# A change to a kernel

A Trainium2 kernel in Tile. Each change is traced through the code before it is run; then its result is given, and at the end why.

## The inputs

From the reference program:

~~~python
D_MODEL = 1024
BATCH = 1
SEQ = 512
DEPTH = 2
MIX_HALF = D_MODEL // 2
GMLP_GROUPS = 4
GMLP_DIM = MIX_HALF // GMLP_GROUPS
GMLP_CHUNK = 128
HGRN_HEADS = 4
HGRN_DK = 128
HGRN_DV = MIX_HALF // HGRN_HEADS
HGRN_CHUNK = 32
A_WIDTH = GMLP_GROUPS * GMLP_DIM
B_KWIDTH = HGRN_HEADS * HGRN_DK
B_VWIDTH = HGRN_HEADS * HGRN_DV
MIX_SPLITS = (A_WIDTH, A_WIDTH, B_KWIDTH, B_KWIDTH, B_VWIDTH, B_VWIDTH)
MIX_IN = 2 * A_WIDTH + 2 * B_KWIDTH + 2 * B_VWIDTH
MIX_OUT = A_WIDTH + B_VWIDTH
RWKV_HEAD = 64
RWKV_HEADS = D_MODEL // RWKV_HEAD
RWKV_DECAY_LORA = 64
RWKV_AAA_LORA = 64
RWKV_GATE_LORA = 128
D_FF = ((8 * D_MODEL // 3 + 127) // 128) * 128
N_EXPERTS = 8
TOP_K = 2
D_FF_EXPERT = D_FF // 2
N_EVEN = (DEPTH + 1) // 2
N_ODD = DEPTH // 2
RMS_EPS = 1e-6
LN_EPS = 1e-5
GN_EPS = 64e-5
F32 = jnp.float32
kernel_name = 'hybrid_gmlp_hgrn2_rwkv7_moe'
_first_inputs = setup_inputs
_narrow_inputs = setup_inputs
~~~

The reference program's inputs, by name, type and shape:

~~~text
x: float32 [1, 512, 1024]
norm_mix_g: float32 [2, 1024]
norm_ffn_g: float32 [2, 1024]
norm_out_g: float32 [1024]
mix_w_in: float32 [1, 1024, 3072]
mix_w_out: float32 [1, 1024, 1024]
gmlp_norm_g: float32 [1, 4, 128]
gmlp_w_s: float32 [1, 4, 128, 128]
gmlp_b_s: float32 [1, 4, 128]
hgrn_lb_logits: float32 [2, 512]
hgrn_onorm_g: float32 [1, 128]
ffn_w_gate: float32 [1, 1024, 2816]
ffn_w_up: float32 [1, 1024, 2816]
ffn_w_down: float32 [1, 2816, 1024]
rwkv_mix: float32 [1, 6, 1024]
rwkv_w_r: float32 [1, 1024, 1024]
rwkv_w_k: float32 [1, 1024, 1024]
rwkv_w_v: float32 [1, 1024, 1024]
rwkv_w_o: float32 [1, 1024, 1024]
rwkv_w0: float32 [1, 1024]
rwkv_w1: float32 [1, 1024, 64]
rwkv_w2: float32 [1, 64, 1024]
rwkv_a0: float32 [1, 1024]
rwkv_a1: float32 [1, 1024, 64]
rwkv_a2: float32 [1, 64, 1024]
rwkv_g1: float32 [1, 1024, 128]
rwkv_g2: float32 [1, 128, 1024]
rwkv_k_k: float32 [1, 1024]
rwkv_k_a: float32 [1, 1024]
rwkv_r_k: float32 [1, 16, 64]
rwkv_ln_g: float32 [1, 1024]
rwkv_ln_b: float32 [1, 1024]
moe_router: float32 [1, 1024, 8]
moe_router_b: float32 [1, 8]
moe_w_gate: float32 [1, 8, 1024, 1408]
moe_w_up: float32 [1, 8, 1024, 1408]
moe_w_down: float32 [1, 8, 1408, 1024]
~~~

## The kernel

This version passes the check below. Parts that the changes do not touch are left out, as marked.

~~~python
from contextlib import ExitStack
import numpy as np
import concourse.bass as bass
import concourse.tile as tile
from concourse import mybir
F32 = mybir.dt.float32
F32R = mybir.dt.float32r
F16 = mybir.dt.float16
BF16 = mybir.dt.bfloat16
U32 = mybir.dt.uint32
I32 = mybir.dt.int32
AF = mybir.ActivationFunctionType
OP = mybir.AluOpType
PS = bass.MemoryType.PSUM
T = 512
D = 1024
KD = D // 128
NTT = T // 128
C = 64
NCH = T // C
# ... lines 21 to 34 left out
def lay_out(i):
# ... lines 36 to 55 left out
    o["w_k"] = _ws(i["rwkv_w_k"][0])
    o["w_rk"] = i["rwkv_w_r"][0].reshape(KD, 128, D)
    o["w_vk"] = i["rwkv_w_v"][0].reshape(KD // 2, 2, 128, 2, 512).transpose(3, 0, 2, 1, 4)
# ... lines 59 to 82 left out
class Trunk:
    def __init__(self, ctx, tc, I):
        self.ctx, self.tc, self.nc, self.I = ctx, tc, tc.nc, I
        nc = self.nc
        self.consts = ctx.enter_context(tc.tile_pool(name="consts", bufs=1))
        self.wp = ctx.enter_context(tc.tile_pool(name="weights", bufs=3))
# ... lines 89 to 122 left out
        self.indr = c.tile([128, KD, 2], F32, name="indr")
        nc.vector.tensor_mul(self.indr, self.ind2[:, None, :].to_broadcast([128, KD, 2]),
                             self.vec[:, VEC["r_k"], None].to_broadcast([128, KD, 2]))
        self.bon = c.tile([128, NTT, 16], F32, name="bon")
        self.eps_gn = c.tile([128, 1], F32, name="eps_gn")
        nc.gpsimd.memset(self.eps_gn, 64e-5)
        nc.scalar.activation(self.bon[:, 0, 0:1], self.eps6, AF.Copy)
    def load_h(self, pool, src):
        self.hp = pool
        self.h = [pool.tile([128, T], F32, name=f"h{k}", bufs=1) for k in range(KD)]
        for k in range(KD):
            (self.nc.sync if k % 2 else self.nc.scalar).dma_start(self.h[k], src[k])
    def v(self, name, j=0):
        s = VEC[name]
        return self.vec[:, s.start + j:s.start + j + 1]
    def ps(self):
        return self.psp.tile([128, 512], F32, name="ps")
    def t(self):
        return self.tmp.tile([128, T], F32, name="tmp", bufs=5)
    def raw_w(self, src):
        kt, m = src.shape[1], src.shape[2]
        raw = self.wp.tile([128, 1024], F32, name="wraw", bufs=3)[:, :kt * m]
        self.nc.sync.dma_start(raw, src.rearrange("p k c -> p (k c)"))
        return raw
    def weight(self, src):
        return self.split_w(self.raw_w(src), src.shape[1])
    def split_w(self, raw, kt):
        nc = self.nc
        n = raw.shape[1]
        hi = self.wp.tile([128, 1024], F32R, name="whi", bufs=2)[:, :n]
        lo = self.wp.tile([128, 1024], F32R, name="wlo", bufs=2)[:, :n]
        nc.scalar.activation(hi, raw, AF.Copy)
        nc.vector.tensor_sub(lo, raw, hi.bitcast(F32))
        return hi.rearrange("p (k c) -> p k c", k=kt), lo.rearrange("p (k c) -> p k c", k=kt)
    def split(self, pool, src, name, bufs):
        nc = self.nc
        hi, lo = (pool.tile([128, T], F32R, name=name, bufs=2 * bufs) for _ in range(2))
        nc.scalar.activation(hi, src, AF.Copy)
        nc.vector.tensor_sub(lo, src, hi.bitcast(F32))
        return hi, lo
    def mm_w(self, ps, w, x, k0, ktot, order=None):
        nc = self.nc
        hi, lo = w
        for m, j in enumerate(order or range(hi.shape[1])):
            k = k0 + m
# ... lines 168 to 174 stand in the diff
        for b in range(nb):
            hi, lo = self.weight(src[b])
            for j in range(nk):
                k = b * nk + j
                xh, xl = x[k]
                for i, ps in enumerate(pss):
                    s = slice(i * 128, (i + 1) * 128)
                    nc.tensor.matmul(ps, xh[:, s], hi[:, j], start=(k == 0), stop=False)
                    nc.tensor.matmul(ps, xh[:, s], lo[:, j], start=False, stop=False)
                    nc.tensor.matmul(ps, xl[:, s], hi[:, j], start=False, stop=(k == nb * nk - 1))
    def square(self, parts, k):
        sq = self.t()
        self.nc.scalar.activation(sq, self.h[k], AF.Square)
        if k:
            self.nc.gpsimd.tensor_add(sq, sq, parts.pop())
        parts.append(sq)
    def rms_stats(self, parts):
        nc = self.nc
        ps = self.ps()
        for i in range(NTT):
            nc.tensor.matmul(ps[:, i:i + 1], parts[0][:, i * 128:(i + 1) * 128], self.mean_col, start=True, stop=True)
        return self.rsqrt(ps[:, :NTT], self.eps6, "rms")
    def rsqrt(self, ms, eps, name):
        nc = self.nc
        n = ms.shape[1]
        s = self.small.tile([128, n], F32, name=name + "s")
        nc.scalar.activation(s, ms, AF.Sqrt, bias=eps[:, 0:1])
        r = self.small.tile([128, n], F32, name=name + "r")
        nc.vector.reciprocal(r, s)
        return r
    def bcast_rows(self, r, out=None):
        nc = self.nc
        rh = self.small.tile([128, NTT], F32R, name="rh")
        nc.vector.tensor_copy(rh, r)
        rl = self.small.tile([128, NTT], F32, name="rl")
        nc.vector.tensor_sub(rl, r, rh.bitcast(F32))
        ps = self.ps()
        for m, z in enumerate((rh.bitcast(F32), rl)):
            d = self.tmp.tile([128, T], F32R, name="tmp", bufs=5)
            for i in range(NTT):
                nc.vector.tensor_scalar(d[:, i * 128:(i + 1) * 128], self.ident, z[:, i:i + 1], None, op0=OP.mult)
            nc.tensor.matmul(ps, self.ones_r, d, start=(m == 0), stop=(m == 1))
        if out is None:
            out = self.hp.tile([128, T + 1], F32, name="rB", bufs=1)[:, 1:]
        nc.scalar.activation(out, ps, AF.Copy)
        return out
    def scaled(self, gname, k, pair):
        hi, lo = pair
        g = self.v(gname, k)
        self.nc.scalar.activation(hi, self.h[k], AF.Copy, scale=g)
        self.nc.vector.scalar_tensor_tensor(lo, self.h[k], g, hi.bitcast(F32), op0=OP.mult, op1=OP.subtract)
        return hi, lo
    def next_pair(self):
        return [self.xgp.tile([128, T + 1], F32R, name="xg", bufs=2 * KD) for _ in range(2)]
    def even_mixer(self):
        nc, tc, I = self.nc, self.tc, self.I
        with ExitStack() as ctx:
# ... lines 232 to 234 left out
            for k in range(KD):
                xg.append(self.scaled("g_mix0", k, [p.tile([128, T], F32R, name="xg", bufs=2 * KD) for _ in range(2)]))
# ... lines 237 to 239 left out
            for hh in range(4):
                pfs.append(self.ps())
                self.mm_w(pfs[hh], self.weight(I["w_f"][hh]) if hh else first, xg, 0, KD)
# ... lines 243 to 268 left out
            scanm = p.tile([128, NCH, C], F32, name="scanm")
# ... lines 270 to 277 left out
            for hh in range(4):
# ... lines 279 to 282 left out
                kk = p.tile([128, NCH, C], F32, name="kk", bufs=4)
                nc.vector.tensor_scalar(kk, f.rearrange("p (c s) -> p c s", c=NCH), -1.0, 1.0, op0=OP.mult, op1=OP.add)
# ... lines 285 to 287 left out
                b3 = b.rearrange("p (c s) -> p c s", c=NCH)
                bc = self.t()
                bc3 = bc.rearrange("p (c s) -> p c s", c=NCH)
                nc.vector.tensor_sub(bc3, b3, b3[:, :, C // 2 - 1:C // 2].to_broadcast([128, NCH, C]))
                ro = p.tile([128, NCH], F32, name="rho", bufs=4)
                nc.vector.tensor_add(ro[:, :NCH - 1], bc3[:, :NCH - 1, C - 1], b3[:, 1:, C // 2 - 1])
                nc.scalar.activation(ro[:, :NCH - 1], ro[:, :NCH - 1], AF.Exp)
                en = self.t()
                nc.scalar.activation(en, bc, AF.Exp, scale=-1.0)
                ep = p.tile([128, NCH, C], F32, name="ep", bufs=4)
                nc.scalar.activation(ep, bc3, AF.Exp)
                nc.vector.tensor_mul(kk, kk, en.rearrange("p (c s) -> p c s", c=NCH))
                k2 = p.tile([128, NCH - 1, C], F32, name="ks", bufs=4)
                nc.vector.tensor_mul(k2, kk[:, :NCH - 1], ro[:, :NCH - 1, None].to_broadcast([128, NCH - 1, C]))
                qd.append(ep)
                kd.append(kk)
                ks.append(k2)
                rho.append(ro)
            for hh in range(4):
                pq = self.ps()
                self.mm_w(pq, self.weight(I["w_q"][hh]), xg, 0, KD)
                q = self.t()
                nc.vector.tensor_mul(q, pq, rB)
                nc.scalar.activation(q, q, AF.Silu)
                nc.vector.tensor_mul(qd[hh], qd[hh], q.rearrange("p (c s) -> p c s", c=NCH))
            pi = [self.ps() for _ in range(NTT)]
            self.mm_x(pi, I["w_i"], xg)
            vi = []
            for i in range(NTT):
                t = p.tile([128, 512], F32, name="tm", bufs=9)
                nc.scalar.activation(t, pi[i], AF.Copy, scale=r[:, i:i + 1])
                vi.append(t)
            sm = []
            for hp in range(2):
# ... lines 322 to 324 left out
                for a in range(2):
                    for c in range(NCH):
# ... lines 327 to 332 left out
            for hh in range(4):
# ... lines 334 to 340 left out
                kst.append(kt)
            po = [self.ps() for _ in range(NTT)]
            R = [None] * 4
            us = []
            def unit_u(g):
                pu = self.ps()
                self.mm_w(pu, self.weight(I["w_u"][g]), xg, 0, KD)
# ... lines 348 to 350 left out
                us.append(u)
            for c in range(NCH):
# ... lines 353 to 355 left out
                if c < NCH - 1:
                    pinc = self.ps()
                for hh in range(4):
# ... lines 359 to 364 left out
                    if c < NCH - 1:
# ... lines 366 to 376 left out
            for i in range(NTT):
# ... lines 378 to 382 left out
                oz.append(o)
# ... lines 384 to 390 left out
            pv = [self.ps() for _ in range(NTT)]
            self.mm_x(pv, I["w_v"], xg)
            vn = []
            mv = p.tile([128, NTT * 4, 2], F32, name="mv", bufs=1)
            for i in range(NTT):
                t = p.tile([128, 512], F32, name="tm", bufs=9)
                nc.scalar.activation(t, pv[i], AF.Gelu_apprx_tanh, scale=r[:, i:i + 1])
                for g in range(4):
                    st = p.tile([128, 6], F32, name="bn", bufs=4)
                    nc.vector.bn_stats(st, t[:, g * 128:(g + 1) * 128])
                    nc.vector.bn_aggr(mv[:, i * 4 + g], st)
                vn.append(t)
# ... lines 403 to 409 left out
            for hh in range(4):
                pz = self.ps()
                self.mm_w(pz, self.weight(I["w_z"][hh]), xg, 0, KD)
# ... lines 413 to 432 left out
            for n in range(KD):
                ps = self.ps()
                self.mm_w(ps, self.weight(I["w_mo"][n]), y, 0, KD, (4, 5, 6, 7, 0, 1, 2, 3))
                nc.vector.tensor_add(self.h[n], self.h[n], ps)
                self.ahead("g_ffn0", n, 0)
    def ahead(self, gname, n, o):
# ... lines 439 to 441 left out
        self.xw.append(self.next_pair())
# ... lines 443 to 445 left out
        self.xg.append([z[:, o:o + T] for z in self.xw[n]])
        self.scaled(gname, n, self.xg[n])
        self.square(self.parts, n)
    def dense_ffn(self):
        nc, tc, I = self.nc, self.tc, self.I
        with ExitStack() as ctx:
# ... lines 452 to 454 left out
            def gate_up(n):
                pg, pu = self.ps(), self.ps()
                self.mm_w(pg, self.weight(I["ffn_g"][n]), xg, 0, KD)
                if n == 0:
                    self.r = self.rms_stats(self.parts)
                self.mm_w(pu, self.weight(I["ffn_u"][n]), xg, 0, KD)
# ... lines 461 to 463 left out
            first.append(gate_up(1))
            for n in range(22):
# ... lines 466 to 472 left out
                y.append(self.split(p, u, "y", 22))
            for n in range(KD):
                ps = self.ps()
                for k0, k1 in ((0, 8), (8, 16), (16, 22)):
                    self.mm_w(ps, self.weight(I["ffn_d"][n, :, k0:k1]), y, k0, 22)
                nc.vector.tensor_add(self.h[n], self.h[n], ps)
                self.ahead("g_mix1", n, 1)
    def rwkv(self, hpool):
        nc, tc, I = self.nc, self.tc, self.I
        NH = 2
        self.ht_d = tc.dram_tile([NTT, 128, D], F32, name="ht_d")
        v_d = tc.dram_tile([T, D], F32, name="v_d")
        kbt_d = tc.dram_tile([NCH, NH, 128, 512], F32, name="kbt_d")
        L, Rt = "left", "right"
        pool = lambda st, name, side: st.enter_context(tc.tile_pool(name=name, bufs=1, side=side, reuse_waits="tile"))
        DEC = float(np.exp(-0.5))
        omm, omka, msk, eps_gn = self.omm, self.omka, self.msk, self.eps_gn
        s_xs, s_xn, s_kb, s_ca, s_xk = (ExitStack() for _ in range(5))
# ... lines 491 to 507 left out
        def keep_rows(i):
            for b in range(2):
# ... lines 510 to 512 left out
                t = xkp.tile([128, T + 1], F32R, name="xk", bufs=16).bitcast(F32)[:, :T]
# ... lines 514 to 518 left out
        def hidden_mm(ws, prev):
            ps = []
            for prev in (prev,):
                hi, lo = ws[prev]
                p_ = self.ps()
                o = 1 - prev
                for k in range(KD):
                    xh, xl = hg[k]
                    nc.tensor.matmul(p_, hi[:, k], xh[:, o:o + T], start=(k == 0), stop=False)
                    nc.tensor.matmul(p_, hi[:, k], xl[:, o:o + T], start=False, stop=False)
                    nc.tensor.matmul(p_, lo[:, k], xh[:, o:o + T], start=False, stop=(k == KD - 1))
                ps.append(p_)
            return ps
        def hidden(ps):
            ts = []
            for prev in (0, 1):
                t = self.t()
                nc.vector.tensor_mul(t, ps[prev], rB[:, 1 - prev:1 - prev + T])
                ts.append(t)
# ... lines 538 to 554 left out
        scanm = cap.tile([128, NCH, C], F32, name="scanm")
        nc.gpsimd.memset(scanm, 1.0)
        nc.gpsimd.memset(scanm[:, :, 0:1], 0.0)
        xkp = pool(s_xk, "xk", Rt)
        xn = []
        for k in range(KD):
# ... lines 561 to 563 left out
            xn.append(t)
# ... lines 565 to 575 left out
        def mixed(i, k, pair):
            t = self.t()
            if i == 3:
                nc.scalar.activation(t, xn[k][:, :T], AF.Copy, scale=self.v("mix", i * 8 + k))
            else:
                nc.vector.tensor_scalar(t, xn[k][:, :T], self.v("mix", i * 8 + k), None, op0=OP.mult)
            x = self.t()
            nc.vector.scalar_tensor_tensor(x, xn[k][:, 1:], omm[:, i * 8 + k:i * 8 + k + 1], t,
                                           op0=OP.mult, op1=OP.add)
            hi, lo = pair
            nc.scalar.activation(hi, x, AF.Copy)
            nc.gpsimd.tensor_sub(lo, x, hi.bitcast(F32))
            return hi, lo
        def stream(i, k):
            return mixed(i, k, xs())
        cum = [cap.tile([128, T], F32, name="cum", bufs=KD) for _ in range(KD)]
        al = {n: cap.tile([128, T], F32, name="al", bufs=KD) for n in range(KD)}
        ahead = stream(0, 0)
        hi2, lo2 = self.weight(I["wa2"])
        for n in range(KD):
            for q, dst, b in ((0, cum, "w0"), (1, al, "a0")):
                s = slice(64 * q, 64 * q + 64)
                p_ = self.ps()
                nc.tensor.matmul(p_, hi2[s, n], wa[0][s], start=True, stop=False)
                nc.tensor.matmul(p_, hi2[s, n], wa[1][s], start=False, stop=False)
                nc.tensor.matmul(p_, lo2[s, n], wa[0][s], start=False, stop=True)
                last = nc.scalar.activation(dst[n], p_, AF.Sigmoid, bias=self.v(b, n))
            nc.vector.tensor_tensor_scan(cum[n], scanm.rearrange("p c s -> p (c s)"), cum[n], 0.0, OP.mult, OP.add)
        t = hidden(h2)
        nc.scalar.activation(t, t, AF.Sigmoid)
        dual = self.consts.tile([128, 2 * T], F32R, name="dual")
        gh = [dual[:, :T], dual[:, T:]]
        nc.scalar.activation(gh[0], t, AF.Copy)
        nc.vector.tensor_sub(gh[1], t, gh[0].bitcast(F32))
        for i in range(NTT):
            keep_rows(i)
        hpool.close()
        s_r = ExitStack()
        rp = pool(s_r, "rwkv", L)
        def after(ins, pre):
            tc.add_manual_dep(ins.ins, pre.ins.name, mybir.DependencyInfo(mybir.DependencyClass.NoSync,
                              mybir.DependencyReason.DATA), reason="one table set at a time")
            return ins
        PE = rp.tile([128, KD, NCH], F32, name="pe")
        KBt = kbp.tile([128, KD, NTT, 4, C], F32, name="KB")
        KB = [KBt[:, n] for n in range(KD)]
        xk = []
        P = [z.rearrange("p (i e s) -> p i e s", i=NTT, e=2) for z in cum]
        RK = [rp.tile([128, NTT, 4, C], F32, name="RK", bufs=KD) for _ in range(KD)]
        pr = [self.ps() for _ in range(KD)]
        for k in range(KD):
            xh, xl = stream(0, k) if k else ahead
            hi, lo = (z[:, 0] for z in self.weight(I["w_rk"][k:k + 1].rearrange("k p c -> p k c")))
            for n in range(KD):
                s = slice(n * 128, (n + 1) * 128)
                nc.tensor.matmul(pr[n], hi[:, s], xh, start=(k == 0), stop=False)
                nc.tensor.matmul(pr[n], hi[:, s], xl, start=False, stop=False)
                nc.tensor.matmul(pr[n], lo[:, s], xh, start=False, stop=(k == KD - 1))
            xk.append(mixed(2, k, [xkp.tile([128, T + 1], F32R, name="xk", bufs=16)[:, :T] for _ in range(2)]))
        for n in range(KD):
            ip = KB[n][:, :, 1:3].rearrange("p i e s -> p i (e s)")
            ex = after(nc.scalar.activation(ip, cum[n].rearrange("p (i s) -> p i s", i=NTT), AF.Exp, scale=DEC), last)
            ex = after(nc.scalar.activation(cum[n], cum[n], AF.Exp, scale=-DEC), last)
            nc.gpsimd.tensor_copy(PE[:, n], cum[n].rearrange("p (c s) -> p c s", c=NCH)[:, :, C - 1])
        for n in range(KD):
            nc.vector.tensor_mul(RK[n][:, :, 0:4:3], pr[n].rearrange("p (i e s) -> p i e s", i=NTT, e=2), P[n])
        bon = self.bon
        prods, rns = {}, {}
        def key1(n):
# ... lines 645 to 651 stand in the diff
            hi, lo = xs()
            nc.scalar.activation(hi, sq, AF.Copy)
            nc.gpsimd.tensor_sub(lo, sq, hi.bitcast(F32))
            nc.scalar.activation(t, al[n], AF.Identity, scale=self.v("k_a", n), bias=omka[:, n:n + 1])
            nc.vector.tensor_mul(t, t, pk)
            nc.vector.tensor_mul(kb[:, :, 0:4:3], t.rearrange("p (i e s) -> p i e s", i=NTT, e=2), kb[:, :, 1:3])
            prods[n] = hi, lo
        def key2(n):
            pq = self.ps()[:8, :128]
            for m, z in enumerate(prods.pop(n)):
                for i in range(NTT):
                    nc.tensor.matmul(pq, ind8[:, i], z[:, i * 128:(i + 1) * 128], start=(m + i == 0),
                                     stop=(m == 1 and i == NTT - 1))
            rn = cap.tile([8, 128], F32, name="rn", bufs=2)
            nc.vector.tensor_scalar(rn, pq, 1e-24, None, op0=OP.max)
            after(nc.scalar.activation(rn, rn, AF.Sqrt), ex)
            nc.vector.reciprocal(rn, rn)
            rh, rl = (cap.tile([8, 128], F32R, name="rr", bufs=4) for _ in range(2))
# ... lines 670 to 683 stand in the diff
            kk = RK[n][:, :, 1:3].rearrange("p i e s -> p i (e s)")
            pb = self.ps()
            for i in range(NTT):
                for m in range(2):
                    nc.tensor.matmul(pb[:, i * 128:(i + 1) * 128], sel8[:, i], rn[m], start=(m == 0), stop=(m == 1))
            nc.vector.tensor_mul(kk, kk, pb.rearrange("p (i s) -> p i s", i=NTT))
            (nc.gpsimd if n < KD - 2 else nc.vector).tensor_mul(a, a, kk)
            nc.vector.tensor_mul(kb[:, :, 1:3], kb[:, :, 1:3], al[n].rearrange("p (i e s) -> p i e s", i=NTT, e=2))
            nc.vector.tensor_mul(RK[n][:, :, 1:3, 1:], RK[n][:, :, 1:3, 1:], P[n][:, :, :, :C - 1])
        def flip(c, hf):
# ... lines 694 to 700 stand in the diff
                nc.gpsimd.tensor_mul(s_, blk, PE[:, n4, c:c + 1].to_broadcast([128, 4, 128]))
            return s_
        def flop(c, hf, s_):
            pt = self.ps()
            for j in range(4):
                nc.tensor.transpose(pt[:, j * 128:(j + 1) * 128], s_[:, j], self.ident)
            kt = self.t()
            nc.scalar.activation(kt, pt, AF.Copy)
            nc.sync.dma_start(kbt_d[c, hf], kt)
        def v_mm(b, kp, pv, w, xs_):
            hi, lo = w
            for j in range(2):
                k = 2 * kp + j
                xh, xl = xs_[j]
# ... lines 715 to 721 stand in the diff
                if i % 2 and not b:
                    nc.vector.tensor_copy(t, pv[i])
                else:
                    nc.scalar.activation(t, pv[i], AF.Copy)
                nc.sync.dma_start(v_d[i * 128:(i + 1) * 128, b * 512:(b + 1) * 512], t)
        xv = []
        def v_prep(k):
            if k < 2:
                pair = [cap.tile([128, T], F32R, name="al", bufs=KD) for _ in range(2)]
            elif k < 4:
                pair = [cap.tile([128, T], F32R, name="cum", bufs=KD) for _ in range(2)]
            else:
                pair = [xkp.tile([128, T + 1], F32R, name="xk", bufs=16)[:, :T] for _ in range(2)]
            xv.append(mixed(3, k, pair))
        for n in range(KD):
# ... lines 737 to 764 stand in the diff
        s_sc, s_inv = ExitStack(), ExitStack()
        scp = pool(s_sc, "scores", L)
        xvp = pool(s_inv, "xv", Rt)
        BS = [[None] * NCH for _ in range(NH)]
        AK = [[None] * NTT for _ in range(NH)]
        NT, XA = [None] * 2, [None] * 2
        flat = "p i e s -> p (i e s)"
        AKt = {}
        for th in range(2):
            for hf in range(NH):
                for i in (2 * th, 2 * th + 1):
                    AKt[hf, i] = scp.tile([128, 4, 2, C], F32, name="ak", bufs=8)
        for th in range(2):
            XA[th] = [scp.tile([128, 2, 16, 32], F32, name="X", bufs=2), None]
        for th in range(2):
            XA[th][1] = scp.tile([128, 2, 16, 32], F32, name="A21", bufs=2)
        def scores(th):
            X, A21 = XA[th]
            for hf in range(NH):
                for c in range(4 * th, 4 * th + 4):
                    e, i = c % 2, c // 2
                    bs = scp.tile([128, 4, 2, C], F32, name="bs", bufs=16)
                    if e == 0:
                        AK[hf][i] = AKt[hf, i]
                    ak = AK[hf][i]
                    nat = slice(64 * e, 64 * e + 64)
                    q0 = 64 * (1 - e)
                    lo, hi = slice(q0, q0 + 32), slice(q0 + 32, q0 + 64)
                    ps = [self.ps().rearrange("p (h t) -> p h t", h=4) for _ in range(2)]
                    for j in range(4):
                        for b in range(2):
                            q = slice(64 * b, 64 * b + 64)
                            blk = lambda z: z[hf * 4 + j].rearrange(flat)[q, c * 128:(c + 1) * 128]
                            nc.tensor.matmul(ps[b][:, j], blk(KB), blk(RK), start=True, stop=True)
                    hs = slice(hf * 8, hf * 8 + 8)
                    for b in range(2):
                        h_ = slice(hf * 8 + b, hf * 8 + 8, 2)
                        mb = msk[:, 0:1, :].to_broadcast([128, 4, C])
                        ma = msk[nat, 1:2, :].to_broadcast([64, 4, C])
                        nc.scalar.activation(X[lo, i % 2, h_], ps[b][lo, :, lo], AF.Copy)
                        nc.scalar.activation(X[hi, i % 2, h_], ps[b][hi, :, hi], AF.Copy)
                        nc.scalar.activation(A21[lo, i % 2, h_], ps[b][lo, :, hi], AF.Copy)
                        if th:
                            nc.scalar.activation(bs[:, :, b], ps[b][:, :, 64 * e:64 * e + 64], AF.Copy)
                            nc.scalar.activation(ak[nat, :, b], ps[b][nat, :, q0:q0 + 64], AF.Copy)
                        else:
                            nc.vector.tensor_mul(bs[:, :, b], ps[b][:, :, 64 * e:64 * e + 64], mb)
                            nc.vector.tensor_mul(ak[nat, :, b], ps[b][nat, :, q0:q0 + 64], ma)
                    BS[hf][c] = bs.rearrange("p a b t -> p (a b) t")
                    if th:
                        for z, j, qs in ((BS[hf][c], 0, (0, 1)), (ak.rearrange("p a b t -> p (a b) t"), 1, (e,))):
                            for q in qs:
                                z_ = z[64 * q:64 * q + 64]
                                nc.gpsimd.affine_select(z_, z_, pattern=[[0, 8], [1, C]], base=-j, channel_multiplier=-1,
                                                        compare_op=OP.is_ge, fill=0.0)
                    if e:
                        AK[hf][i] = AK[hf][i].rearrange("p a b t -> p (a b) t")
                    yield
        NN = [None] * 2
        def invert(th):
            X = XA[th][0].rearrange("p i h t -> p (i h) t")
            sq = lambda: xsp.tile([128, 32, 32], F32, name="xs", bufs=2)
            A = sq()
            nc.vector.transpose(A, X.rearrange("p n t -> p t n"))
            N = sq()
            nc.vector.memset(N, 0.0)
            nc.vector.memset(N.rearrange("p a b -> p (a b)")[:, 0:1024:33], -1.0)
            for j in range(31):
                m, w = 31 - j, j + 1
                t = A[:, :w, :m].rearrange("p b a -> p a b")
                nc.vector.tensor_mul(t, A[:, j + 1:, j:j + 1].to_broadcast([128, m, w]),
                                     N[:, j:j + 1, :w].to_broadcast([128, m, w]))
                nc.vector.tensor_sub(N[:, j + 1:, :w], N[:, j + 1:, :w], t)
                yield
            NTc = sq()
            nc.vector.transpose(NTc.rearrange("p n t -> p t n"), N)
            NNc = scp.tile([128, 32, 32], F32, name="X", bufs=2)
            nc.vector.transpose(NNc.rearrange("p n s -> p s n"), N.rearrange("p t s -> p s t"))
            NN[th] = NTc, NNc
            yield
        def run(g, n=99):
            for _ in range(n):
                if next(g, "end") == "end":
                    return
        def merge(th):
            NTc, NNc = NN[th]
            nt = ntp.tile([128, 32, 64], F32, name="nt", bufs=2)
            for q in range(2):
                a, b = slice(64 * q, 64 * q + 32), slice(64 * q + 32, 64 * q + 64)
                nc.gpsimd.memset(nt[b, :, :32], 0.0)
                nc.scalar.activation(nt[b, :, 32:], NTc[b], AF.Copy)
                nc.vector.tensor_copy(nt[a, :, :32], NTc[a])
            NT[th] = nt
            A21 = XA[th][1].rearrange("p i h t -> p (i h) t")
            G = [self.t().rearrange("p (n s) -> p n s", n=16) for _ in range(2)]
            S_ = [(b, e) for b in range(2) for e in range(2)]
            part = {e: (slice(64 - 64 * e, 96 - 64 * e), slice(96 - 64 * e, 128 - 64 * e)) for e in range(2)}
            pg = {k: self.ps().rearrange("p (n s) -> p n s", n=16) for k in S_}
            for b, e in S_:
                lo, hi = part[e]
                for n in range(16):
                    nc.tensor.matmul(pg[b, e][hi, n], A21[lo, 16 * b + n], NNc[lo, 16 * b + n], start=True, stop=True)
                nc.scalar.activation(G[b][hi], pg[b, e][hi], AF.Copy)
            pm = {k: self.ps().rearrange("p (n s) -> p n s", n=16) for k in S_}
            for b, e in S_:
                lo, hi = part[e]
# ... lines 871 to 908 stand in the diff
        Sb = [sp.tile([128, KD, 128], F32, name="S", bufs=2) for _ in range(2)]
        for j in range(2):
            for q in range(2):
                nc.gpsimd.memset(Sb[j][64 * q:64 * q + 64, :, 64 - 64 * q:128 - 64 * q], 0.0)
        SP = [[None] * NCH for _ in range(NH)]
        st = {}
        def step1(hf, c):
            e, i = c % 2, c // 2
            nat, opp = slice(64 * e, 64 * e + 64), slice(64 * (1 - e), 64 * (1 - e) + 64)
            vu = sp.tile([128, 512], F32, name="vu", bufs=3)
            nc.sync.dma_start(vu[nat], v_d[c * 64:(c + 1) * 64, hf * 512:(hf + 1) * 512])
            kt = None
            if c < NCH - 1:
                kt = sp.tile([128, 512], F32, name="kt", bufs=3)
                nc.sync.dma_start(kt, kbt_d[c, hf])
            pyz = self.ps()
            if c:
                for j in range(4):
                    n = hf * 4 + j
                    nc.tensor.matmul(pyz[:, j * 128:(j + 1) * 128], RK[n].rearrange(flat)[:, c * 128:(c + 1) * 128],
                                     Sb[(c - 1) % 2][:, n], start=(j == 0), stop=False, skip_group_check=True)
            for hd in range(8):
                hs = slice(hd * 64, hd * 64 + 64)
                nc.tensor.matmul(pyz[opp, hs], AK[hf][i][nat, hd], vu[nat, hs], start=(c == 0 and hd == 0), stop=False,
                                 skip_group_check=True)
            z = self.t()
            nc.scalar.activation(z[opp], pyz[opp], AF.Copy)
            st[hf] = e, i, nat, opp, vu, kt, pyz, z
        def step2(hf, c):
            e, i, nat, opp, vu, kt, pyz, z = st[hf]
            pu = self.ps()
            for hd in range(8):
                hs = slice(hd * 64, hd * 64 + 64)
                nc.tensor.matmul(pu[opp, hs], NT[i // 2][opp, (i % 2) * 16 + hf * 8 + hd], z[opp, hs], start=True, stop=True)
            nc.vector.tensor_copy(vu[opp], pu[opp])
        def step3(hf, c):
            e, i, nat, opp, vu, kt, pyz, z = st[hf]
            if c == NCH - 1:
                return
            n4 = slice(hf * 4, hf * 4 + 4)
            pst = self.ps()[:, :256].rearrange("p (n v) -> p n v", n=4)
            for hd in range(8):
                j, q = divmod(hd, 2)
                nc.tensor.matmul(pst[64 * q:64 * q + 64, j], kt[:, hd * 64:hd * 64 + 64], vu[:, hd * 64:hd * 64 + 64],
                                 start=True, stop=True)
# ... lines 954 to 961 left out
            if c < NCH - 2:
                s_ = SP[hf][c + 1] = sp.tile([128, 4, 64], F32, name="SP", bufs=2)
                for q in range(2):
                    d = slice(64 * q, 64 * q + 64)
                    nc.gpsimd.tensor_mul(s_[d], S[d, n4, d], PE[d, n4, c + 1:c + 2].to_broadcast([64, 4, 64]))
        def step4(hf, c):
            e, i, nat, opp, vu, kt, pyz, z = st[hf]
# ... lines 969 to 972 left out
            if e == 0:
                if i < 2:
                    Y[i, hf] = sp.tile([128, 512], F32, name="Y", bufs=4)
# ... lines 976 to 1008 left out
        def steps(c):
            for f in (step1, step2, step3, step4):
                for hf in range(NH):
                    f(hf, c)
        def steps(c, g=None):
            for f in (step1, step2, step3, step4):
                for hf in range(NH):
                    f(hf, c)
                    if g:
                        run(g, 1)
        for c in range(4):
            steps(c, inv)
        run(inv)
        merge(1)
        lng, lnb = (scp.tile([128, D], F32, name="X", bufs=2) for _ in range(2))
        for j, z in enumerate((lng, lnb)):
            src = I["ln_gb"]
            nc.sync.dma_start(z, bass.AP(tensor=src.tensor, offset=src.offset + j * D, ap=[[0, 128], [1, D]]))
        g2 = [scp.tile([128, D], F32R, name="A21", bufs=2) for _ in range(2)]
# ... lines 1028 to 1030 left out
        def half(a):
            out = []
            for m in range(KD // 2):
# ... lines 1034 to 1039 left out
                for n in (2 * m, 2 * m + 1):
# ... lines 1041 to 1044 left out
                    out.append((z[:, 0], z[:, 1]))
            return out
        held, raws, yy = {}, {}, {}
        order = [(b, kp) for b in range(2) for kp in range(KD // 2)]
        def out_mm(hf, pss, done):
            for m, (b, kp) in enumerate(order[::-1] if hf else order):
                if not (hf and m < 2):
                    if not (hf and m < 3):
                        raws[b, kp] = self.raw_w(I["w_oo"][b, kp])
                    held[b, kp] = self.split_w(raws[b, kp], 2)
                hi, lo = held[b, kp]
                for j in range(2):
                    yh, yl = yy[hf][2 * kp + j]
                    first, last = m % 4 == 0 and j == 0, m % 4 == 3 and j == 1
                    for a in range(2):
                        s = slice(a * 128, a * 128 + 128)
                        for z, w, f, l in ((yh, hi, first, False), (yh, lo, False, False), (yl, hi, False, last)):
# ... lines 1062 to 1075 left out
        for c in range(4, NCH):
# ... lines 1077 to 1096 left out
    def open_mw(self):
        st = ExitStack()
        self.mw = st.enter_context(self.tc.tile_pool(name="moew", bufs=1, side="left", reuse_waits="tile"))
        self.eraw = []
        self.mw_close = st.close
# ... lines 1102 to 1105 left out
    def moe(self, out, rw, stop=False):
        nc, tc, I = self.nc, self.tc, self.I
# ... lines 1108 to 1110 left out
        st = ExitStack()
        def pool(name, side, **kw):
            return st.enter_context(tc.tile_pool(name=name, bufs=1, side=side, reuse_waits="tile", **kw))
        def w_load(j):
            raw = self.mw.tile([128, 1024], F32, name="eraw", bufs=MW)
            nc.sync.dma_start(raw, I["e_w"][j // NP, j % NP])
            self.eraw.append(raw)
        banks = lambda n: [self.ps() for _ in range(n)]
# ... lines 1119 to 1121 left out
        kp = pool("keep", Rt)
        p = pool("moe", Rt)
        ht = [kp.tile([128, D], F32, name="ht", bufs=NTT) for _ in range(NTT)]
# ... lines 1125 to 1132 left out
        oB = self.bcast_load(kp, I["rows"], D, D, "oB")
# ... lines 1134 to 1165 left out
        small = lambda name, *s, dt=F32: kp.tile([128, *s], dt, name=name)
# ... lines 1167 to 1174 left out
        def route(hf, X0, X1, Z, pss):
            h2 = slice(2 * hf, 2 * hf + 2)
            for a in range(2):
# ... lines 1178 to 1185 left out
                for b, Xb in enumerate((X0, X1)):
# ... lines 1187 to 1233 left out
            for a in range(2):
# ... lines 1235 to 1240 left out
                x16.append(x)
# ... lines 1242 to 1256 left out
        if stop:
# ... lines 1258 to 1260 left out
            st.close()
# ... lines 1262 to 1300 left out
        for c0, c1_ in zip(cuts, cuts[1:]):
            while c0 < c1_:
                n = min(128, c1_ - c0)
                tiles.append((c0, n))
                c0 += n
        def pieces(e):
            o = []
            for j, (s, n) in enumerate(tiles):
                a, b = max(s, e * CAP), min(s + n, (e + 1) * CAP)
                if a < b:
                    o.append((j, a - s, a - e * CAP, b - a))
            return o
        xes = {}
        def gather(e):
# ... lines 1315 to 1333 left out
            if e == NE - 1:
                for j, (c, n) in enumerate(LAST_ROWS):
# ... lines 1336 to 1353 left out
        def take(j):
            prepare(j + AHEAD)
            return conv.pop(j)
# ... lines 1357 to 1361 left out
        fss = kp.tile([128, NTT, 2], F32, name="fss")
        zo = {}
        def emit_rows(e, b):
            done = []
            for j, (s, n) in enumerate(tiles):
                if e * CAP < s + n <= (e + 1) * CAP:
# ... lines 1368 to 1370 left out
                    if e == NE - 1 and b:
                        yh, yl = (spare(F32R) for _ in range(2))
# ... lines 1373 to 1381 left out
            elif e == NE - 1:
                for i in range(NTT):
                    last(i, 0, came[i])
                for i in range(NTT):
                    t = self.ps()
                    for m, (j, n, y) in enumerate(done):
                        nc.tensor.matmul(t, back[:n, j, i * 128:(i + 1) * 128], y[:n], start=(m == 0),
                                         stop=(m == len(done) - 1))
                    last(i, b, t)
        def spare(dt=F32):
            return self.mw.tile([128, 1024], dt, name="eraw", bufs=MW)[:, :512]
        def last(i, b, t):
# ... lines 1394 to 1406 left out
        def combine(t, i, b, w, pre=None):
            hs = ht[i][:, b * 512:(b + 1) * 512]
            op = nc.vector.scalar_tensor_tensor(hs, t, w, hs, op0=OP.mult, op1=OP.add)
            if pre is not None:
                tc.add_manual_dep(op.ins, pre.ins.name, mybir.DependencyInfo(mybir.DependencyClass.NoSync,
# ... lines 1412 to 1415 left out
        def rows(u_op):
            while len(came) > (2 if todo else 0):
                t, k, i, b = came.pop(0)
                combine(t, i, b, early[:, 1, i:i + 1] if k else src[:, 0, 1, i:i + 1], u_op)
            for _ in range(2):
                if todo:
                    k, i, b = todo.pop(0)
                    came.append((fetch(k, i, b, NE - 2), k, i, b))
        gather(0)
        for e in range(NE):
            xe = xes.pop(e)
            hh = q.tile([128, 2, FF, CAP], F16, name="hh", bufs=2)
            for f in range(FF):
                ps = []
                for a in range(2):
                    w = take(e * NP + 2 * f + a)
                    ps.append(self.ps()[:, :CAP])
# ... lines 1433 to 1463 left out
        st.close()
# ... lines 1465 to 1477 left out
    def overflow(self, ht, oh, wgt, ovf, cnti, x16, isx, oB, out):
        nc, tc, I = self.nc, self.tc, self.I
        top = nc.values_load(cnti[0:1, NE:NE + 1], min_val=0, max_val=T)
        with tc.If(top > CAP):
            with tc.tile_pool(name="over", bufs=1, side="left") as p:
# ... lines 1483 to 1489 left out
                xg = [p.tile([128, T], F32, name="xg", bufs=KD) for _ in range(KD)]
# ... lines 1491 to 1508 left out
    def over_expert(self, e, p, xg, go, ht):
        nc, I = self.nc, self.I
        hid = []
        for f in range(FF):
# ... lines 1513 to 1522 left out
            hid.append(y)
        po = [[self.ps() for _ in range(2)] for _ in range(NTT)]
# ... lines 1525 to 1538 left out
def trunk(tc, I, out, stages=("mix", "ffn", "rwkv", "moe")):
# ... lines 1540 to 1579 left out
~~~

## The check

Each version is built for the chip and then run in the instruction-level simulator with its race detector on. The run must end, and the outputs must be finite and agree with the reference within bounds. A version can fail by a data race, a semaphore race, a deadlock, NaN or inf, wrong values, a read of memory that it has not written, or a refusal by the build. The simulator fills memory that was never written with NaN and refuses most reads of bytes that still belong to an earlier tile. Tile gives a tile its slot at its first write; tiles of one tag take their slots in the order in which the code first writes them, while other ready work may be reordered; a deadlock over slots is found when the kernel is built. The race detector takes semaphore waits and drains, with what follows from them, as order. Queue order serves between TensorE's matmuls and transposes, except in the row-tile case below; on another engine it does not order a compute instruction's write after an earlier compute instruction's read, whatever the distance. It also counts as data races, when nothing orders them, two engines on one PSUM bank and 32-partition quadrant, reads included; two matmuls from different row tiles of one tiling mode into one bank and quadrant; and two Pool instructions in which different Q7 cores both read or both write the same 16 partitions, the cores being counted from each operand's start partition. A wait on an engine's compute instruction covers its earlier compute instructions. Most reads of SBUF or PSUM bytes last written under another tensor's name are refused, padding included.

## Change 1, to the kernel above

~~~diff
--- before.py
+++ after.py
@@ -168,7 +168,8 @@
             xh, xl = x[k0 + j]
             nc.tensor.matmul(ps, hi[:, j], xh, start=(k == 0), stop=False)
             nc.tensor.matmul(ps, hi[:, j], xl, start=False, stop=False)
-            nc.tensor.matmul(ps, lo[:, j], xh, start=False, stop=(k == ktot - 1))
+            last = nc.tensor.matmul(ps, lo[:, j], xh, start=False, stop=(k == ktot - 1))
+        return last
     def mm_x(self, pss, src, x):
         nc = self.nc
         nb, nk = src.shape[0], src.shape[2]
@@ -645,7 +646,7 @@
             kb, kk = KB[n], RK[n][:, :, 1:3].rearrange("p i e s -> p i (e s)")
             pk = self.ps()
             pk3 = pk.rearrange("p (i s) -> p i s", i=NTT)
-            self.mm_w(pk, self.weight(I["w_k"][n]), xk, 0, KD)
+            mmk[n] = self.mm_w(pk, self.weight(I["w_k"][n]), xk, 0, KD)
             nc.scalar.activation(kk, pk3, AF.Copy, scale=self.v("k_k", n))
             sq, t = self.t(), self.t()
             nc.scalar.activation(sq.rearrange("p (i s) -> p i s", i=NTT), kk, AF.Square)
@@ -670,14 +671,17 @@
             nc.vector.tensor_copy(rh, rn)
             nc.vector.tensor_sub(rl, rn, rh.bitcast(F32))
             rns[n] = rh, rl
-        def bonus(n):
-            pq = self.ps()[:, :8].rearrange("p (i h) -> p i h", i=NTT)
+        zs, mmk = {}, {}
+        def bonus_z(n):
             z = self.t().rearrange("p (i e s) -> p i e s", i=NTT, e=2)
             for e in range(2):
                 nc.gpsimd.tensor_mul(z[:, :, e], RK[n][:, :, 3 * e], KB[n][:, :, 3 * e])
-            z = z.rearrange("p i e s -> p (i e s)")
+            zs[n] = z.rearrange("p i e s -> p (i e s)")
+        def bonus(n, pre):
+            z = zs.pop(n)
+            pq = self.ps()[:, :8].rearrange("p (i h) -> p i h", i=NTT)
             for i in range(NTT):
-                nc.tensor.matmul(pq[:, i], z[:, i * 128:(i + 1) * 128], self.indr[:, n], start=True, stop=True)
+                after(nc.tensor.matmul(pq[:, i], z[:, i * 128:(i + 1) * 128], self.indr[:, n], start=True, stop=True), pre)
             nc.scalar.activation(bon[:, :, 2 * n:2 * n + 2], pq, AF.Copy)
         def key3(n):
             rn, kb, a = rns.pop(n), KB[n], al[n].rearrange("p (i s) -> p i s", i=NTT)
@@ -694,7 +698,7 @@
             n4 = slice(hf * 4, hf * 4 + 4)
             s_ = self.t().rearrange("p (n t) -> p n t", n=4)
             blk = KBt[:, n4].rearrange("p n i e s -> p n (i e s)")[:, :, c * 128:(c + 1) * 128]
-            if hf:
+            if hf == 0 and c % 2:
                 for j in range(4):
                     nc.scalar.activation(s_[:, j], blk[:, j], AF.Copy, scale=PE[:, 4 * hf + j, c:c + 1])
             else:
@@ -715,7 +719,8 @@
                 for i in range(NTT):
                     s = slice(i * 128, (i + 1) * 128)
                     for x, w_, st, sp in ((xh, hi, k == 0, False), (xh, lo, False, False), (xl, hi, False, k == KD - 1)):
-                        nc.tensor.matmul(pv[i], x[:, s], w_[:, j], start=st, stop=sp)
+                        last = nc.tensor.matmul(pv[i], x[:, s], w_[:, j], start=st, stop=sp)
+            return last
         def v_out(b, pv):
             for i in range(NTT):
                 t = self.t()
@@ -737,28 +742,43 @@
             if n >= KD - 3:
                 v_prep(n - KD + 3)
             key1(n)
+            bonus_z(n)
             if n:
-                bonus(n - 1)
+                bonus(n - 1, mmk[n])
             if n > 1:
                 key2(n - 2)
             if n > 2:
                 key3(n - 3)
         pv = [self.ps() for _ in range(NTT)]
+        hf0 = iter(range(NCH - 1))
+        pend = []
+        def hf0_flips(n):
+            for c in [c for c, _ in zip(hf0, range(n))]:
+                pend.append((c, flip(c, 0)))
+                if len(pend) > 1:
+                    c, s_ = pend.pop(0)
+                    flop(c, 0, s_)
         v_prep(3)
-        v_mm(0, 0, pv, self.weight(I["w_vk"][0, 0]), xv[0:2])
+        m = v_mm(0, 0, pv, self.weight(I["w_vk"][0, 0]), xv[0:2])
         key2(KD - 2)
-        bonus(KD - 1)
+        bonus(KD - 1, m)
         v_prep(4)
         key3(KD - 3)
+        hf0_flips(2)
         v_mm(0, 1, pv, self.weight(I["w_vk"][0, 1]), xv[2:4])
         key2(KD - 1)
         v_prep(5)
         key3(KD - 2)
         v_prep(6)
+        hf0_flips(2)
         v_mm(0, 2, pv, self.weight(I["w_vk"][0, 2]), xv[4:6])
         key3(KD - 1)
         v_prep(7)
+        hf0_flips(2)
         v_mm(0, 3, pv, self.weight(I["w_vk"][0, 3]), xv[6:8])
+        hf0_flips(1)
+        flop(pend[0][0], 0, pend[0][1])
+        v_out(0, pv)
         v_out(0, pv)
         s_xk.close()
         s_ca.close()
@@ -871,38 +891,42 @@
                 for n in range(16):
                     nc.tensor.matmul(pm[b, e][lo, n], G[b][hi, n], nt[hi, 16 * b + n, 32:], start=True, stop=True)
                 nc.scalar.activation(nt[lo, 16 * b:16 * b + 16, 32:], pm[b, e][lo], AF.Copy)
-        fl = [(c, hf) for c in range(NCH - 1) for hf in range(NH)]
-        pend = [(f, flip(*f)) for f in fl[:2]]
-        nf = 2
-        for _ in scores(0):
-            for _ in range(2):
-                if nf < len(fl):
-                    pend.append((fl[nf], flip(*fl[nf])))
-                    nf += 1
-                if pend:
-                    f, s_ = pend.pop(0)
-                    flop(*f, s_)
+        pend = [(0, flip(0, 1))]
+        for c, _ in enumerate(scores(0)):
+            if c < NCH - 2:
+                pend.append((c + 1, flip(c + 1, 1)))
+            if pend:
+                f, s_ = pend.pop(0)
+                flop(f, 1, s_)
         inv = invert(0)
         pv = [self.ps() for _ in range(NTT)]
         pair = lambda: (lambda z: [z[:, 0], z[:, 1]])(xvp.tile([128, 2, T], F32R, name="xv", bufs=2))
         xv = [mixed(3, 0, pair()), mixed(3, 1, pair())]
         w = self.weight(I["w_vk"][1, 0])
         run(inv, 2)
+        def v_next(kp):
+            v_mm(1, kp, pv, vw.pop(), xv[2 * kp:2 * kp + 2])
+            if kp < 3:
+                for k in (2 * kp + 2, 2 * kp + 3):
+                    xv.append(mixed(3, k, pair()))
+                vw.append(self.weight(I["w_vk"][1, kp + 1]))
+        vw = [w]
         for m, _ in enumerate(scores(1)):
-            if m % 2:
-                v_mm(1, m // 2, pv, w, xv[m - 1:m + 1])
-                if m < 7:
-                    xv += [mixed(3, m + 1, pair()), mixed(3, m + 2, pair())]
-                    w = self.weight(I["w_vk"][1, m // 2 + 1])
+            if m in (2, 5):
+                v_next(m // 3)
             run(inv, 3)
+        v_next(2)
+        run(inv)
+        inv = invert(1)
+        run(inv, 4)
+        v_next(3)
         v_out(1, pv)
-        run(inv)
         s_inv.close()
         s_kb.close()
         s_xn.close()
         ntp = pool(s_sc, "nt", L)
         merge(0)
-        inv = invert(1)
+        run(inv, 2)
         s_s = ExitStack()
         sp = s_s.enter_context(tc.tile_pool(name="scan", bufs=1, side=Rt, reuse_waits="tile"))
         Y = {}
~~~

### Trace

1. Hunks in order.
 - `mm_w` returns its last matmul. No buffer changes.
 - `key1` stores that matmul in `mmk[n]`.
 - `bonus` is split. `bonus_z` writes a `tmp` tile, kept in `zs`. `bonus(n, pre)` takes a `ps` bank and pins its matmuls behind `pre`.
 - `flip`: the ScalarE branch now serves `hf == 0 and c % 2`, all else GpSimd.
 - `v_mm` returns its last matmul.
 - Main loop and tail: `bonus_z`, `hf0_flips` over an iterator `hf0`, a final `flop`, and `v_out(0, pv)` twice. Touches `tmp`, `ps`, `kbt_d[c, 0]`, `v_d`.
 - Scores section: only `hf` 1 is flipped there. `v_next` moves the `v_mm` calls. `invert(1)` starts before `merge(0)`, on tag `xs` with 2 slots.

2. Returned matmuls. `last` in `mm_w` is bound for every m, since `order or range(hi.shape[1])` is not empty. In `v_mm` the name `last` becomes local and is not read before it is set; `st` is the local loop name as before. `zs, mmk = {}, {}` runs before the loop first calls `key1(0)`, so the closure finds it. This closes.

3. `bonus` order. Trip n=0: `key1(0)`, `bonus_z(0)`. Trip n=1: `key1(1)`, `bonus_z(1)`, `bonus(0, mmk[1])`. Trip n=7: `bonus(6, mmk[7])`. Afterwards `bonus(KD - 1, m)` pops z(7), with m the last matmul of `v_mm(0, 0)`. Each key is written once and popped once. The NoSync edge runs from a TensorE instruction to an earlier TensorE instruction, so, slots apart (step 4), no circle comes from it.
 Does z(n) read RK or KB after `key3` changes them? `bonus_z` reads planes 0 and 3; `key3` changes planes 1 and 2. Closed.

4. `tmp` has 5 slots. At trip n, z(n-1) is held while `key1(n)` takes `sq` and `t`, then z(n) is taken: four tiles. `v_prep` in trips 5 to 7 takes two more, which are freed once its pair is written. z(n-1) is freed by matmuls that wait for `mmk[n]`, and that matmul needs `xk`, weights and a bank but no `tmp` slot. At the tail, one pending flip, one new flip and one `kt` make three. No cycle is found.

5. `flip` for `hf` 0 reads KB and PE for n = 0 to 3. `key3` for 0 to 4 runs in the loop and `key3(KD - 3)`, which is 5, runs before the first `hf0_flips(2)`. The data is final. The GpSimd branch multiplies SBUF by SBUF, with no PSUM operand. Closed.

6. Does `hf0_flips` cover every c? The iterator is `hf0 = iter(range(NCH - 1))`, c = 0 to 6. The line is `[c for c, _ in zip(hf0, range(n))]`. `zip` asks its first argument first, and only then `range(n)`.
 - Call 1, n=2: pulls 0 with 0, and 1 with 1. Then it pulls 2 from `hf0` and finds `range(2)` empty, so 2 is dropped. List [0, 1]. flop(0) is issued; `pend` holds 1.
 - Call 2, n=2: 3, 4; then 5 is pulled and dropped. flop(1), flop(3); `pend` holds 4.
 - Call 3, n=2: 6, then `hf0` is exhausted. List [6]. flop(4); `pend` holds 6.
 - Call 4, n=1: nothing.
 - `flop(pend[0][0], 0, pend[0][1])` is flop(6).
 So `kbt_d[c, 0]` is written for c = 0, 1, 3, 4, 6. Chunks 2 and 5 are lost.

7. Does another line write them? The only printed writer is `nc.sync.dma_start(kbt_d[c, hf], kt)` in `flop`. The scores section now calls `flop(f, 1, s_)` only: c=0 is flipped first, then c+1 up to 6 while `c < NCH - 2`, that is c = 0 to 5. `scores(0)` yields 8 times (2 halves, 4 chunks), so f = 0 to 6 are flopped. `hf` 1 is complete and `hf` 0 is not mended.

8. The reader: `step1(hf, c)` has `if c < NCH - 1:` then `nc.sync.dma_start(kt, kbt_d[c, hf])`. The loop `for c in range(4): steps(c, inv)` reaches `step1(0, 2)`, which loads `kbt_d[2, 0]`, a [128, 512] block of a DRAM tile that nothing in this kernel wrote. `step3` multiplies that `kt` with `vu` into the state. The same happens at c=5. The bytes hold the NaN fill.

9. Twice `v_out(0, pv)`. The second call reads the four banks again and writes the same bytes to `v_d`. The banks are still held for its reads. The second DMA to the same DRAM rows is a write after a write, which Tile tracks through the access history. It costs time; the values are equal.

10. `v_next`. `scores(1)` yields m = 0 to 7; m=2 gives kp 0 and m=5 gives kp 1; kp 2 and 3 follow. `vw` holds one weight at each pop: `w`, then kp 1, 2, 3. xv grows 2, 4, 6, 8, and `xv[6:8]` exists for kp 3. The `xv` tag has 2 slots, and each refill follows the `v_mm` that read the old pair. Closed.

11. Early `invert(1)`. Under `invert(0)`, tag `xs` holds A, N, then NTc in A's slot, with NTc live until `merge(0)`. `invert(1)` puts A in N's slot, and its N then needs NTc's slot. `run(inv, 4)` writes that N in program text before `merge(0)`. Is it a circle? `merge(0)` needs NTc, NNc, A21, `tmp` slots, `ps` banks and the `nt` space freed by the closed pools, whose readers include score matmuls, `flip`, `mixed` and `v_mm`. None reads N of `invert(1)`. Other ready work may pass the waiting memset, and `merge(0)` writes no `xs` tile. No cycle shows in the printed lines. The left-out lines on where `xsp` sits do not alter this.

12. Weighing. Step 11 is a possible slot risk that does not close into a circle. Steps 6 to 8 hold on every schedule: `zip` drops chunks 2 and 5, and the scan loads the first of them from DRAM never written. NaN in the outputs would be its consequence, but the read comes first. The forecast is a failure by a read of memory never written, at the `kbt_d[2, 0]` load.

Verdict before the run: it reads memory that it has not written, or goes out of bounds (chance of passing: 3 in 100).

### Result

The version produced NaN or inf.

~~~text
NonfiniteError: kbt_d_4250 has 65536 nan elements, 100%
~~~

## Trying a fix

Step 6 found it: `zip(hf0, range(n))` drops chunks 2 and 5. The 65536 NaN elements are 128 × 512, one whole unwritten block; 100% fits the load of `kbt_d[2, 0]` in step 8. The repair must stop before drawing from `hf0`, so `range(n)` goes first.

~~~diff
--- before.py
+++ after.py
@@ -754,5 +754,5 @@
         pend = []
         def hf0_flips(n):
-            for c in [c for c, _ in zip(hf0, range(n))]:
+            for c in [c for _, c in zip(range(n), hf0)]:
                 pend.append((c, flip(c, 0)))
                 if len(pend) > 1:
~~~

The calls now draw 2, 2, 2 and 1 chunks, so all seven blocks of half 0 are written, the last by the final `flop`. Two more flips pass through `tmp`, still one pending at a time. The failing version built, so the early `invert(1)` made no circle; the added work brings none in sight. The doubled `v_out(0, pv)` rewrites equal bytes. The code after chunk 2 of the scan has yet to run, which is the remaining risk. Chance of passing: 90 in 100.

The patched version passed the check.

The pass confirms the cure with the whole change kept; the patched version was not run on a chip. It adds no order and gives up nothing of the change. The forecast's "still one pending at a time" is false within a call: `pend` holds two flips between `append` and `pop`. The doubled `v_out(0, pv)` passed too; its second line stores the same bytes again and could be dropped. No run tested the other hunks alone.

## Why change 1 failed

The deciding rule is Python's, from the code's own call: `zip` asks its arguments from left to right, so a shared iterator placed first loses an item each time a shorter second argument ends the loop. Before the change, the list `fl` held all 14 pairs of chunk and half, and `nf` stepped through it without skipping one. A chip would be harmed too (not run): the scan would use whatever the DRAM held for those two blocks.

The trace in hindsight. The forecast before the run was right about the cause; steps 6 to 8 decided it. Step 12 expected NaN "in the outputs" as a later consequence, after a failure by a read of memory never written. The result was NaN or inf, reported already in the `kbt_d` tile, so the kind of failure named in step 12 and in the verdict was missed.

The patched version kept the doubled `v_out` of step 9, the early `invert(1)` of step 11 and the `tmp` use of step 4, and it built and passed. The store is harmless in the check, and neither a slot deadlock nor a shortage of `tmp` slots follows. Step 11 had rested partly on left-out lines about `xsp`.

To carry over. When a loop over all pairs is split into batches drawn from a shared iterator, run each batch by hand with the argument order of `zip`, and compare the set of blocks written with the set later loaded.
